# A change to a kernel

A Trainium2 kernel in raw Bass. Each change is traced through the code before it is run; then its result is given, and at the end why.

## The inputs

From the reference program:

~~~python
D_MODEL = 1024
BATCH = 1
SEQ = 2048
DEPTH = 1
DEC_BATCH = 8
DEC_SEQ = 1
PAST_LEN = 16384
PAGE_SIZE = 128
D_MIX = D_MODEL
W_A = D_MIX // 2
W_B = D_MIX - W_A
CHUNK = 128
H_A = 4
P_A = W_A // H_A
GROUP_B = 16
G_B = W_B // GROUP_B
N_STATE = 64
D_IN = 2 * W_A + W_B
N_EXPERTS = 16
N_EXPERT_GROUPS = 4
EXPERTS_PER_GROUP = N_EXPERTS // N_EXPERT_GROUPS
TOP_K = 2
D_FF_EXPERT = D_MODEL // 4
DEEPNORM_ALPHA = (2 * DEPTH) ** 0.25
DEEPNORM_BETA = (8 * DEPTH) ** -0.25
LN_EPS = 1e-5
DT_MIN = 1e-3
DT_MAX = 1e-1
kernel_name = "hymba_gmlp_s5_sharedrouter_moe_step"
~~~

The reference program's inputs, by name, type and shape:

~~~text
x_prompt: float32 [1, 2048, 1024]
x_sample: float32 [8, 1, 1024]
state_ssm_re: float32 [1, 8, 32, 64]
state_ssm_im: float32 [1, 8, 32, 64]
w_in: float32 [1, 1024, 1536]
w_out: float32 [1, 1024, 1024]
ln_v_g: float32 [1, 512]
ln_v_b: float32 [1, 512]
w_s: float32 [1, 4, 128, 128]
b_s: float32 [1, 4, 128]
ssm_a_re: float32 [1, 32, 64]
ssm_a_im: float32 [1, 32, 64]
ssm_log_dt: float32 [1, 32]
ssm_b_re: float32 [1, 32, 64, 16]
ssm_b_im: float32 [1, 32, 64, 16]
ssm_c_re: float32 [1, 32, 16, 64]
ssm_c_im: float32 [1, 32, 16, 64]
ssm_d: float32 [1, 32, 16]
w_glu: float32 [1, 32, 16, 16]
b_glu: float32 [1, 32, 16]
ln1_g: float32 [1, 1024]
ln1_b: float32 [1, 1024]
ln2_g: float32 [1, 1024]
ln2_b: float32 [1, 1024]
w_router: float32 [1024, 16]
router_bias: float32 [16]
w_gate: float32 [1, 16, 1024, 256]
w_up: float32 [1, 16, 1024, 256]
w_down: float32 [1, 16, 256, 1024]
~~~

## The kernel

This version passes the check below. Parts that the changes do not touch are left out, as marked.

~~~python
from contextlib import ExitStack, contextmanager
import concourse.bass as bass
from concourse import mybir
P = 128
F32 = mybir.dt.float32
I32 = mybir.dt.int32
U32 = mybir.dt.uint32
ACT = mybir.ActivationFunctionType
ALU = mybir.AluOpType
AX = mybir.AxisListType.X
D = 1024
KD = D // P
SEQ = 2048
NS = 8
WA = 512
FT = WA // P
HA = 4
G, Q, N = 32, 16, 64
PAIRS = G // 2
L = 16
HALF = L // 2
K = SEQ // L
SUP = 512
NSUP = SEQ // SUP
KS = SUP // L
# ... lines 26 to 46 left out
class Chain:
# ... lines 48 to 61 left out
        self.before, self.per = self.n, per
        self.base, self.n = i * per + self.before, 0
    def leave(self, times):
        assert self.n == self.per, f"{self.n} steps an iteration, not {self.per}"
        self.base, self.n = None, self.before + times * self.per
# ... lines 67 to 69 left out
def hybrid_step(nc, a, o):
    ctx = ExitStack()
    with ctx, nc.allow_non_contiguous_dma(reason="small parameters are laid out by state"):
        KB = 1024
# ... lines 74 to 97 left out
        ident = sb("ident", [P, P])
        ya = sb("ya", [P, FT, SEQ])
# ... lines 100 to 102 left out
        cb_re, cb_im = sb("cb_re", [P, PAIRS, 2, Q]), sb("cb_im", [P, PAIRS, 2, Q])
        k_lag = sb("k_lag", [P, 2, WA])
        xts = sb("xts", [P, KD, NS])
        mixs = sb("mixs", [NS, 2, WA])
# ... lines 107 to 110 left out
        w_xs = sb("w_xs", [P, KD, WA], where=pa)
        xt = sb("xt", [P, KD, SEQ], where=pa)
        pb = Place(nc, base + 80 * KB)
        w_u = sb("w_u", [P, KD, WA], where=pb)
        xin = sb("xin", [P, 4, D], where=pb)
        ust = sb("ust", [P, 4, L, KS], where=pb)
        v_re, v_im = sb("v_re", [P, 4, L, Q], where=pb), sb("v_im", [P, 4, L, Q], where=pb)
        q_mat = sb("q_mat", [P, 2, 2, L, Q], where=pb)
        s_mat = sb("s_mat", [P, 2, 4 * P], where=pb)
# ... lines 120 to 122 left out
        craw = s_mat[:, 0, :].rearrange("p (m t n) -> p m t n", m=2, t=2)
# ... lines 124 to 128 left out
        tv = sb("tv", [P, 4, L * Q], where=pb)
        tq = sb("tq", [P, 4, L * Q], where=pb)
        d_row = sb("d_row", [P, G, Q], where=pb)
        with phase() as ph:
            tp = [ph.enter_context(nc.psum_tensor(f"tp{i}", [P, SUP], F32)) for i in range(2)]
            pxs = [ph.enter_context(nc.psum_tensor(f"pxs{i}", [P, SUP], F32)) for i in range(2)]
            pu = [ph.enter_context(nc.psum_tensor(f"pu{i}", [P, SUP], F32)) for i in range(2)]
            pst = ph.enter_context(nc.psum_tensor("pst", [P, 4 * P], F32))
            pkv = ph.enter_context(nc.psum_tensor("pkv", [P, 2, 2 * Q], F32))
            (id_zero, id_ready, w_xs_in, w_u_in, w_v_in, xs_in, prm_in, b_in, c_in, d_in,
             xt_act, xt_dve, xs_prod, u_prod, xs_out, u_out, c_turned, c_copied, st_prod,
             st_out, kv_prod, kv_out, v_ready, q_ready, par3, sin1, lam_ready, cq_ready, ust_ready,
             dch, ach, gch, xsT_prod, xsT_out, k_stored, d_masked, kz, us_prod, us_out) = sems("""id_zero id_ready w_xs_in w_u_in w_v_in
             xs_in prm_in b_in c_in d_in xt_act xt_dve xs_prod u_prod xs_out
             u_out c_turned c_copied st_prod st_out kv_prod kv_out v_ready q_ready par3 sin1 lam_ready
             cq_ready ust_ready dch ach gch xsT_prod xsT_out k_stored d_masked kz us_prod us_out""")
            load_x = [phase_sem(f"x_loaded{i}") for i in range(4)]
            turned = [phase_sem(f"tile_turned{i}") for i in range(4)]
            ust_stored = [phase_sem(f"ust_stored{i}") for i in range(4)]
            q_stored = [phase_sem(f"q_stored{i}") for i in range(2)]
            s_stored = [phase_sem(f"s_stored{i}") for i in range(2)]
# ... lines 150 to 153 left out
            def _(sp):
                for c in range(4):
                    sp.dma_start(xin[:, c, :], x_rows[c * P:(c + 1) * P, :]).then_inc(load_x[c], 16)
                    if c == 0:
                        sp.dma_start(w_xs[:], w_in[:, :, 2 * WA:3 * WA]).then_inc(w_xs_in, 16)
                sp.dma_start(w_u[:], w_in[:, :, 0:WA]).then_inc(w_u_in, 16)
                def stores(s):
# ... lines 161 to 167 stand in the diff
                    for c in range(4):
                        sp.wait_ge(turned[c], s + 1)
                        sp.dma_start(xin[:, c, :], x_rows[bass.ds((s * 4 + 4 + c) * P, P), :]).then_inc(load_x[c], 16)
                    stores(s)
                stores(NSUP - 1)
                sp.wait_ge(us_prod, 1)
                sp.dma_start(w_xs[:], w_in[:, :, WA:2 * WA]).then_inc(w_v_in, 16)
# ... lines 175 to 177 left out
                for h in range(2):
                    sp.dma_start(k_dram[h * P:(h + 1) * P, :], k_lag[:, h, :]).then_inc(k_stored, 16)
                sp.dma_start(k_dram[2 * P:, :], tv[0:(HALF - 1) * Q].rearrange("p a b -> p (a b)")[:, 0:WA]).then_inc(k_stored, 16)
                sp.wait_ge(k_stored, 64)
                sp.wait_ge(w_v_in, 16)
                for f in range(FT):
                    sp.wait_ge(ust_stored[f], NSUP * 16)
                for b in range(2):
                    sp.wait_ge(s_stored[b], PAIRS // 2 * 16)
                    sp.wait_ge(q_stored[b], PAIRS // 2 * 16)
            @block.gpsimd
            def _(gp):
                gp.memset(ident[:], 0.0).then_inc(id_zero, 1)
                gp.wait_ge(id_zero, 1)
                gp.affine_select(out=ident[:], in_=ident[:], compare_op=ALU.not_equal, fill=1.0, base=0,
# ... lines 193 to 204 left out
                gp.wait_ge(cq_ready, 1)
                lag_re = p_re[:, 1:L + 1, :].rearrange("p d c -> p c d")
                lag_im = p_im[:, 1:L + 1, :].rearrange("p d c -> p c d")
                def q_pair(pair, b):
                    sh = [P, L, Q]
                    lr = lag_re[:, pair, :].unsqueeze(2).broadcast_to(sh)
                    li = lag_im[:, pair, :].unsqueeze(2).broadcast_to(sh)
                    cr = c_re[:, pair, :].unsqueeze(1).broadcast_to(sh)
                    cn = c_ni[:, pair, :].unsqueeze(1).broadcast_to(sh)
                    t = [tq[:, k, :].rearrange("p (d q) -> p d q", q=Q) for k in range(4)]
                    for k, (x, y) in enumerate([(cr, lr), (cn, li), (cn, lr), (cr, li)]):
# ... lines 216 to 224 left out
                with gp.Fori(0, PAIRS // 2 - 1) as i:
# ... lines 226 to 231 left out
                    ch.leave(PAIRS // 2 - 1)
            @block.scalar
            def _(act):
# ... lines 235 to 241 left out
                for m, name in enumerate(("ssm_c_re", "ssm_c_im")):
                    for t in range(2):
                        for h in range(2):
                            act.dma_start(craw[:, m, t, h * N:(h + 1) * N],
# ... lines 246 to 251 stand in the diff
                act.wait_ge(c_turned, 1)
                pc = pst[:, :].rearrange("p (m c) -> p m c", m=2)
                nc.scalar.copy(c_re[:].rearrange("p a b -> p (a b)"), pc[:, 0, :]).then_inc(c_copied, 1)
# ... lines 255 to 269 stand in the diff
            def _(dve):
# ... lines 271 to 276 stand in the diff
                def exp(out, x, k, r, whole):
                    ch(v.tensor_scalar(k, x, 1.4426950408889634, ROUND, ALU.mult, ALU.add))
                    ch(v.tensor_scalar(k, k, -ROUND, None, ALU.add))
                    ch(v.tensor_scalar(k, k, -126.0, 127.0, ALU.max, ALU.min))
# ... lines 281 to 299 left out
                for part in (TWO_PI_HI, TWO_PI_MID, TWO_PI_LO):
                    ch(v.scalar_tensor_tensor(ang, T[8], -part, ang, ALU.mult, ALU.add))
# ... lines 302 to 307 left out
                for part, pw in ((0, p_re), (1, p_im)):
                    ch.mark(v.tensor_tensor(pw[:, 1, :], T[4], unit[:, part, :], ALU.mult))
# ... lines 310 to 313 left out
                while have < L:
# ... lines 315 to 334 left out
                for k, (x, y) in enumerate([(nr, are), (ni, aim), (ni, are), (nr, aim)]):
# ... lines 336 to 345 left out
                for k, (x, y) in enumerate([(zr, braw[:, 0]), (zi, braw[:, 1]), (zr, braw[:, 1]), (zi, braw[:, 0])]):
# ... lines 347 to 353 left out
                for src, dst in ((c_re, cb_re), (c_ni, cb_im)):
# ... lines 355 to 357 left out
                v.memset(tm[:, 2, :], 0.0).then_inc(cq_ready, 1)
                def v_pair(pair, b):
                    sh = [P, L, Q]
                    lr, li = (x[:, pair, :].unsqueeze(2).broadcast_to(sh) for x in (lv_re, lv_im))
                    br, bi = (x[:, pair, :].unsqueeze(1).broadcast_to(sh) for x in (bb_re, bb_im))
                    t = [tv[:, k, :].rearrange("p (d q) -> p d q", q=Q) for k in range(4)]
                    for k, (x, y) in enumerate([(lr, br), (li, bi), (lr, bi), (li, br)]):
                        ch.mark(v.tensor_tensor(t[k], x, y, ALU.mult))
# ... lines 366 to 398 stand in the diff
                dve.wait_ge(kv_out, PAIRS)
                ch(v.tensor_tensor(k_lag[96:P, 1, :], k_lag[96:P, 1, :],
                                   d_row[96:P].rearrange("p g q -> p (g q)"), ALU.add))
                ch(v.memset(tv[:], 0.0))
                v.memset(tm[:, 2, :], 0.0).then_inc(kz, 1)
            @block.tensor
# ... lines 405 to 410 stand in the diff
                        mm = t.transpose(pst[:, (2 * m + h) * P:(2 * m + h + 1) * P], craw[:, m, h, :], ident[:])
                mm.then_inc(c_turned, 1)
                pe.wait_ge(xs_in, 16)
                for k in range(KD):
                    mm = t.transpose(tp[0][:, k * NS:(k + 1) * NS], xsin[:, k * P:(k + 1) * P], ident[0:NS, 0:NS])
# ... lines 416 to 468 stand in the diff
                        mm = t.matmul(banks[0][0:NS, :], xts[:, k, :], w[:, k, :], start=(k == 0), stop=(k == KD - 1))
                    mm.then_inc(us_prod, 1)
        pc = Place(nc, base + 80 * KB)
        cos_k, sin_k = sb("cos_k", [P, PAIRS, K], where=pc), sb("sin_k", [P, PAIRS, K], where=pc)
        us1 = sb("us1", [P, G, NS], where=Place(nc, Place.END - G * NS * 4))
        toep = sb("toep", [P, L, WA], where=pc)
        with phase() as ph:
# ... lines 476 to 481 left out
            vg = sb("vg", [P, 4, WA], where=pt)
            vn = sb("vn", [P, 4, WA], where=pt)
            wsr = vg[:, 3, :].rearrange("p (h m) -> p h m", h=HA)
            gt = k_lag
# ... lines 486 to 493 left out
            gs_row, bs8 = mixs[:, 1, :], sb("bs8", [NS, WA], where=pt)
            w00 = sb("w00", [NS, 2, HA], where=pt)
            pv = [ph.enter_context(nc.psum_tensor(f"pv{i}", [P, WA], F32)) for i in range(2)]
# ... lines 497 to 499 left out
            psv = ph.enter_context(nc.psum_tensor("psv", [NS, WA], F32))
# ... lines 501 to 509 left out
            def _(sp):
# ... lines 511 to 513 left out
                sp.dma_start(gs_row, bass.AP(tensor=a["ln_v_g"].tensor, offset=0, ap=[[0, NS], [1, WA]])).then_inc(smp_in, 16)
                sp.dma_start(bs8[:], bass.AP(tensor=a["ln_v_b"].tensor, offset=0, ap=[[0, NS], [1, WA]])).then_inc(smp_in, 16)
# ... lines 516 to 518 left out
                for j in range(L):
                    sp.dma_start(toep[:, j, :], k_dram[(L - 1 - j) * Q:(L - 1 - j) * Q + P, :]).then_inc(toep_in, 16)
# ... lines 521 to 523 left out
                sp.wait_ge(toep_in, L * 16)
# ... lines 525 to 546 left out
            def _(act):
                act.wait_ge(w_turned, 1)
                nc.scalar.copy(wst[:], pw[:, :, :]).then_inc(w_copied, 1)
                def gelus(i, first):
                    for b in range(4):
# ... lines 552 to 554 left out
                        nc.scalar.activation(vg[:, b, :], pv[b % 2][:, :], ACT.Gelu_apprx_tanh).then_inc(v_gelu, 1)
# ... lines 556 to 560 left out
                nc.scalar.activation(vg[0:NS, 0, :], psv[:, :], ACT.Gelu_apprx_tanh).then_inc(vs_gelu, 1)
            @block.vector
            def _(dve):
# ... lines 564 to 629 left out
                def gate_tile(c, b):
# ... lines 631 to 635 left out
                    part = ya[:, :, bass.ds(c * P, P)]
                    v.tensor_tensor(part, gt[:, b % 2, :].rearrange("p (h l) -> p h l", h=HA), part, ALU.mult).then_inc(gated, 1)
# ... lines 638 to 658 left out
                v.tensor_tensor(mixs[:, 0, :], gt[0:NS, 1, :], us[:, 0, :], ALU.mult).then_inc(mixa_set, 1)
                dve.wait_ge(w_turned, 2)
                v.tensor_copy(mixs_t[:, 0:FT, :], pmt[:, :].rearrange("p (f s) -> p f s", s=NS)).then_inc(mixa_set, 1)
# ... lines 662 to 697 left out
        yb = sb("yb", [P, FT, SEQ], where=Place(nc, base))
        w_out = sb("w_out", [P, KD, D], where=Place(nc, base + 32 * KB))
        w_out_in = nc.alloc_semaphore("w_out_in")
        with phase() as ph:
# ... lines 702 to 714 left out
            sg = sb("sg", [P, 2, SUP], where=ps_)
# ... lines 716 to 718 left out
            ys_row = sb("ys_row", [NS, WA], where=ps_)
# ... lines 720 to 722 left out
            wglu = sb("wglu", [P, FT, Q], where=pt)
            wbd = k_lag[:, 0, :].rearrange("p (f g q) -> p f g q", f=FT, g=8)
            bglu = sb("bglu", [P, FT], where=pt)
            d8 = k_lag[0:NS, 1, :]
            yts = sb("yts", [P, 2, FT, NS], where=pt)
            pst = [ph.enter_context(nc.psum_tensor(f"p_state{i}", [P, 2, P + NS], F32)) for i in range(2)]
            py = [[ph.enter_context(nc.psum_tensor(f"p_y{i}{g}", [P, 2, L, Q], F32)) for g in range(2)] for i in range(2)]
            ptr = [ph.enter_context(nc.psum_tensor(f"p_turn{i}", [P, 4, P], F32)) for i in range(2)]
            pgl = [py[1][g][:].rearrange("p g j q -> p (g j q)") for g in range(2)]
            (wg_in, wg_set, col_in, s_prod, y_prod, w_rot, h_set, bus_set, y_gelu, y_turned, yb_set,
             glu_prod, glu_sig, glu_set, cdch, h0_in, h0_turned, h0_set, hs_set, ys_prod, ys_set, ys_gelu, ys_turned,
             ys_copied, gs_prod, gs_sig, mix_set, st_turned, st_copied, out_stored, fin_set, fin_turned,
             fin_copied, v_zero) = sems("""wg_in wg_set c_col_in s_prod y_prod w_rot h_set bus_set
             y_gelu y_turned yb_set glu_prod glu_sig glu_set cdch h0_in h0_turned h0_set hs_set ys_prod ys_set ys_gelu
             ys_turned ys_copied gs_prod gs_sig mix_set st_turned st_copied out_stored fin_set fin_turned fin_copied
# ... lines 738 to 743 left out
            def _(sp):
                def u_view(pair, h, g):
                    return u_dram[bass.ds((pair * 2 + g) * Q, Q), h * HALF:(h + 1) * HALF, :].rearrange("q j k -> j q k")
                def load(pair, b):
                    for h in range(2):
                        for g in range(2):
                            sp.dma_start(umat[:, b, h, g, 0:K], u_view(pair, h, g)).then_inc(pair_in[b], 16)
                    sp.dma_start(umat[:, b, 1, :, K:K + NS], us1[:, bass.ds(pair * 2, 2), :]).then_inc(pair_in[b], 16)
                    sp.dma_start(sq[:, b], sq_dram[pair]).then_inc(pair_in[b], 16)
                for b in range(PS):
                    load(b, b)
                with sp.Fori(0, PAIRS // PS - 1) as i:
# ... lines 756 to 766 stand in the diff
                sp.wait_ge(st_copied, 8)
                sp.dma_start(o["re_sample"][0].rearrange("s g n -> s (g n)"), h_rows[:, 0, :]).then_inc(out_stored, 16)
                sp.dma_start(o["im_sample"][0].rearrange("s g n -> s (g n)"), h_rows[:, 1, :]).then_inc(out_stored, 16)
                sp.wait_ge(out_stored, 64)
            @block.gpsimd
            def _(gp):
                gp.dma_start(wglu[:], bass.AP(tensor=a["w_glu"].tensor, offset=0,
                             ap=[[Q, P], [P * Q, FT], [1, Q]])).then_inc(wg_in, 16)
                gp.dma_start(bglu[:], bass.AP(tensor=a["b_glu"].tensor, offset=0, ap=[[1, P], [P, FT]])).then_inc(col_in, 16)
                gp.dma_start(d8, bass.AP(tensor=a["ssm_d"].tensor, offset=0, ap=[[0, NS], [1, WA]])).then_inc(col_in, 16)
                gp.wait_ge(wg_in, 16)
                gp.tensor_copy(wbd, wglu[:].unsqueeze(2).broadcast_to([P, FT, 8, Q])).then_inc(wg_set, 1)
                gp.wait_ge(wg_set, 1)
                gp.affine_select(out=wbd, in_=wbd, compare_op=ALU.is_ge, fill=0.0, base=0,
                                 pattern=[[0, FT], [-Q, 8], [0, Q]], channel_multiplier=1).then_inc(wg_set, 1)
                gp.wait_ge(wg_set, 2)
                gp.affine_select(out=wbd, in_=wbd, compare_op=ALU.is_ge, fill=0.0, base=Q - 1,
                                 pattern=[[0, FT], [Q, 8], [0, Q]], channel_multiplier=-1).then_inc(wg_set, 1)
            @block.scalar
            def _(act):
                def quad(i):
                    for b in range(4):
                        act.wait_ge(y_prod, i * 4 + b + 1)
                        for g in range(2):
                            nc.scalar.activation(ytok[:, :, 2 * b + g, :], py[b % 2][g][:, 0],
                                                 ACT.Gelu_apprx_tanh).then_inc(y_gelu, 1)
                    for j in range(4):
                        act.wait_ge(y_turned, i * 4 + j + 1)
                        nc.scalar.copy(yb[:, i, :].rearrange("p (k j) -> p j k", j=L)[:, 4 * j:4 * j + 4, :],
# ... lines 796 to 811 stand in the diff
                                         bias=bglu[:, f:f + 1]).then_inc(gs_sig, 1)
            @block.vector
            def _(dve):
                v = nc.vector
# ... lines 816 to 819 left out
                def scan_pair(pair, b, first):
                    dve.wait_ge(s_prod, pair + 1)
                    c, s = cos_k[:, pair, :], sin_k[:, pair, :]
                    sr, si = pst[b][:, 0, 0:K], pst[b][:, 1, 0:K]
                    t = [rot[:, k, :] for k in range(8)]
                    for k, (x, y) in enumerate([(c, sr), (s, si), (c, si), (s, sr)]):
                        ch.mark(v.tensor_tensor(t[k], x, y, ALU.mult))
                    v.tensor_copy(bus[:, :, pair, :], pst[b][:, :, K:K + NS]).then_inc(bus_set, 1)
# ... lines 828 to 831 left out
                    dve.wait_ge(w_rot, pair + 1)
                    decay = r16[:, pair:pair + 1] if isinstance(pair, int) else r16[:, bass.ds(pair, 1)]
# ... lines 834 to 837 left out
                    for k, (x, y) in enumerate([(c, t[6]), (s, t[7]), (c, t[7]), (s, t[6])]):
                        ch.mark(v.tensor_tensor(t[k], x, y, ALU.mult))
                    ch.settle()
                    if not first:
                        dve.wait_ge(y_prod, pair - 1)
# ... lines 843 to 845 left out
                    dve.wait_ge(h_set, pair + 1)
                    fp = fin[:, :, pair:pair + 1] if isinstance(pair, int) else fin[:, :, bass.ds(pair, 1)]
# ... lines 848 to 850 left out
                with dve.Fori(1, PAIRS // 2) as i:
                    ch.enter(i - 1, 26)
                    for b in range(2):
                        scan_pair(i * 2 + b, b, False)
                    ch.leave(PAIRS // 2 - 1)
# ... lines 856 to 861 stand in the diff
                              .rearrange("p (r c s) -> p r c s", r=2, c=PAIRS)).then_inc(h0_set, 1)
                dve.wait_ge(h0_set, 1)
                sh = [P, PAIRS, NS]
                lr, li = (x[:, 1, :].unsqueeze(2).broadcast_to(sh) for x in (p_re, p_im))
                for k, (x, y) in enumerate([(lr, h0[:, 0]), (li, h0[:, 1]), (lr, h0[:, 1]), (li, h0[:, 0])]):
# ... lines 867 to 874 left out
                ch(v.tensor_tensor(ys_row[:], d8, us[:, 1, :], ALU.mult))
                dve.wait_ge(ys_prod, 1)
                v.tensor_tensor(ys_row[:], psy[:, :], ys_row[:], ALU.add).then_inc(ys_set, 1)
                for n in range(8):
# ... lines 879 to 888 stand in the diff
            def _(pe):
                t = nc.tensor
                def states(pair, slot, first, count):
                    b = slot % 2
                    pe.wait_ge(pair_in[slot], count * 96)
                    if not first:
                        pe.wait_ge(w_rot, pair - 1)
                        pe.wait_ge(bus_set, pair - 1)
                    for r in range(2):
                        for g in range(2):
                            lhs = [smat[:, slot, h, r, g * N:(g + 1) * N] for h in range(2)]
                            dst = pst[b][g * N:(g + 1) * N, r, :]
# ... lines 901 to 904 left out
                def outputs(pair, slot, first):
                    b = slot % 2
                    if not first:
                        pe.wait_ge(y_gelu, pair * 2 - 2)
                    for g in range(2):
                        dst = py[b][g][:, 0]
                        col = (pair * 2 + g) * Q
                        t.matmul(dst, umat[:, slot, 0, g, 0:K], toep[:, :, bass.ds(col, Q)], start=True, stop=False)
                        t.matmul(dst[:, HALF:L, :], umat[:, slot, 1, g, 0:K], toep[:, 0:HALF, bass.ds(col, Q)],
                                 start=False, stop=False)
                    pe.wait_ge(h_set, pair + 1)
# ... lines 916 to 920 left out
                    mm.then_inc(y_prod, 1)
                def quad(i, first, last):
                    for b in range(4):
                        if not (last and b == 3):
# ... lines 925 to 927 left out
                    for j in range(L):
                        if j % 4 == 0 and not (first and j < 8):
                            pe.wait_ge(yb_set, i * 4 + j // 4 - 1)
                        mm = t.transpose(ptr[j // 4 % 2][:, j % 4, :], ytok[:, j].rearrange("p g q -> p (g q)"), ident[:])
# ... lines 932 to 935 left out
                with pe.Fori(1, QUADS - 1) as i:
                    quad(i, False, False)
                quad(QUADS - 1, False, True)
                pe.wait_ge(fin_set, 1)
                pe.wait_ge(yb_set, 4 * QUADS)
# ... lines 941 to 946 stand in the diff
                    for c in range(PAIRS):
                        mm = t.transpose(flat[:, (r * PAIRS + c) * NS:(r * PAIRS + c + 1) * NS],
                                         h_rows[:, r, c * P:(c + 1) * P], ident[0:NS, 0:NS])
                mm.then_inc(h0_turned, 1)
                pe.wait_ge(hs_set, 2)
                for c in range(PAIRS):
                    dst = psy[:, c * 2 * Q:(c + 1) * 2 * Q]
                    t.matmul(dst, h0[:, 0, c, :], cb_re[:, c].rearrange("p h q -> p (h q)"), start=True, stop=False)
                    mm = t.matmul(dst, h0[:, 1, c, :], cb_im[:, c].rearrange("p h q -> p (h q)"), start=False, stop=True)
                mm.then_inc(ys_prod, 1)
                pe.wait_ge(fin_copied, 1)
                for n in range(8):
                    if n >= 2:
                        pe.wait_ge(st_copied, n - 1)
                    for c in range(4):
                        mm = t.transpose(ptr[n % 2][0:NS, c, :], h0[:, n // 4, (n % 4) * 4 + c, :], ident[:])
                    mm.then_inc(st_turned, 1)
                pe.wait_ge(ys_gelu, 1)
# ... lines 965 to 977 stand in the diff
                                  yts[:, 0, f, :], start=True, stop=True)
                mm.then_inc(gs_prod, 1)
        TILES = CH + 1
        late = Place(nc, base + 150 * KB)
        scores = sb("scores", [P, TILES, E], where=late)
        w_slots = sb("w_slots", [P, 4, 3 * KD * FF], where=Place(nc, base + 53 * KB))
        with phase() as ph:
# ... lines 985 to 989 left out
            x1t = sb("x1t", [P, 2, KD, P], where=pt)
            mixt = sb("mixt", [P, 2, KD, P], where=pt)
            g1_row, b1_row = sb("g1_row", [P, D], where=pt), sb("b1_row", [P, D], where=pt)
            w_r = sb("w_r", [P, KD, E], where=pt)
# ... lines 994 to 998 left out
            po = [[ph.enter_context(nc.psum_tensor(f"p_out{i}{n}", [P, SUP], F32)) for n in range(2)] for i in range(2)]
# ... lines 1000 to 1009 left out
            def _(sp):
# ... lines 1011 to 1021 left out
                with sp.Fori(0, CH // 2 - 1) as i:
                    for b in range(2):
                        sp.wait_ge(z_set, i * 4 + 2 * b + 2)
                        sp.dma_start(xres[:, b, :], a["x_prompt"][0, bass.ds((i * 2 + 2 + b) * P, P), :]).then_inc(xres_in[b], 16)
# ... lines 1026 to 1040 left out
            def _(gp):
# ... lines 1042 to 1044 left out
                def copies(c, b, first):
# ... lines 1046 to 1048 left out
                    gp.tensor_copy(mixt[:, b, 0:FT], ya[:, :, cols]).then_inc(mix_copied, 1)
                    gp.tensor_copy(mixt[:, b, FT:KD], yb[:, :, cols]).then_inc(mix_copied, 1)
# ... lines 1051 to 1063 left out
            def _(act):
                def tile(c, b, half, n=P):
# ... lines 1066 to 1072 left out
                    nc.scalar.copy(x1t[:, b, 0:4, 0:n], ptr[0][:, :, 0:n]).then_inc(x1t_act, 1)
# ... lines 1074 to 1088 left out
            def _(dve):
# ... lines 1090 to 1113 left out
                def turn(c, b, first=False, n=P):
                    dve.wait_ge(x1_turned, c + 1)
                    if not first:
                        dve.wait_ge(r_prod, c - 1)
                    v.tensor_copy(x1t[:, b, 4:8, 0:n], ptr[1][:, :, 0:n]).then_inc(x1t_dve, 1)
# ... lines 1119 to 1136 left out
            def _(pe):
# ... lines 1138 to 1147 left out
                def turn(c, b, first, n=P):
                    pe.wait_ge(x1_set, c + 1)
                    if not first:
                        pe.wait_ge(x1t_act, c)
                        pe.wait_ge(x1t_dve, c)
                    for k in range(KD):
                        mm = t.transpose(ptr[k // 4][:, k % 4, 0:n], x1[0:n, b, k * P:(k + 1) * P], ident[0:n, 0:n])
                    mm.then_inc(x1_turned, 1)
# ... lines 1156 to 1163 left out
                pe.wait_ge(w_out_in, 16)
# ... lines 1165 to 1195 left out
        with phase() as ph:
# ... lines 1197 to 1262 left out
            def _(gp):
# ... lines 1264 to 1284 left out
                def gather(i, b, first):
# ... lines 1286 to 1288 left out
                    gp.tensor_copy(gi[:, b:b + 1], g_idx[:, bass.ds(i, 1)]).then_inc(gi_set, 1)
# ... lines 1290 to 1293 left out
                def add(i, b, first):
                    if not first:
                        gp.wait_ge(added, i * 16)
                    gp.tensor_copy(si[:, b:b + 1], s_idx[:, bass.ds(i, 1)]).then_inc(si_set, 1)
# ... lines 1298 to 1317 left out
            def _(dve):
# ... lines 1319 to 1421 left out
                def turn(i, b):
                    dve.wait_ge(x_turned, i + 1)
                    v.tensor_copy(xgt[:, b, 4:8, :], pt_x[1][:, :, :]).then_inc(xt_dve, 1)
# ... lines 1425 to 1433 left out
                def result(i, b, first):
# ... lines 1435 to 1437 left out
                    v.tensor_copy(yo[:, b, SUP:D], pd[1][:, :]).then_inc(yo_dve, 1)
# ... lines 1439 to 1457 left out
            def _(act):
                def turn(i):
                    act.wait_ge(x_turned, i + 1)
                def turn_b(i, b):
                    act.wait_ge(x_turned, i + 1)
                    nc.scalar.copy(xgt[:, b, 0:4, :], pt_x[0][:, :, :]).then_inc(xt_act, 1)
# ... lines 1464 to 1472 left out
                def result(i, b, first):
# ... lines 1474 to 1476 left out
                    nc.scalar.copy(yo[:, b, 0:SUP], pd[0][:, :]).then_inc(yo_act, 1)
# ... lines 1478 to 1488 left out
            def _(pe):
# ... lines 1490 to 1508 left out
                def turn(i, b, first):
                    pe.wait_ge(xg_in[b], (i - b) * (16 // GS) + 16)
                    if not first:
                        pe.wait_ge(xt_act, i)
                        pe.wait_ge(xt_dve, i)
                    for k in range(KD):
                        mm = t.transpose(pt_x[k // 4][:, k % 4, :], xg[:, b, k:D:KD], ident[:])
                    mm.then_inc(x_turned, 1)
                def gate_up(i, b, first):
# ... lines 1518 to 1520 left out
                    pe.wait_ge(xt_act, i + 1)
                    pe.wait_ge(xt_dve, i + 1)
# ... lines 1523 to 1566 left out
        with phase() as ph:
# ... lines 1568 to 1581 left out
            def _(sp):
# ... lines 1583 to 1586 left out
                with sp.Fori(0, CH // SL - 1) as i:
                    for b in range(SL):
                        sp.wait_ge(out_set, i * SL + b + 1)
                        sp.dma_start(zi[:, b, :], acc_dram[bass.ds((i * SL + SL + b) * P, P), :]).then_inc(acc_in[b], 16)
# ... lines 1591 to 1593 left out
            def _(act):
                with act.Fori(0, CH // SL) as i:
                    for b in range(SL):
                        act.wait_ge(out_set, i * SL + b + 1)
                        act.dma_start(o["y_prompt"][0, bass.ds((i * SL + b) * P, P), :], zo[:, b, :]).then_inc(y_stored[b], 16)
# ... lines 1599 to 1614 left out
            def _(dve):
                v = nc.vector
                ch = Chain(dve, gdch)
                def norm(c, b, turn, n=P):
                    dve.wait_ge(acc_in[b], (turn + 1) * 16)
# ... lines 1620 to 1627 left out
                    if not (isinstance(turn, int) and turn == 0):
                        dve.wait_ge(y_stored[b], turn * 16)
# ... lines 1630 to 1656 left out
~~~

## The check

Each version is built for the chip and then run in the instruction-level simulator with its race detector on. The run must end, and the outputs must be finite and agree with the reference within bounds. A version can fail by a data race, a semaphore race, a deadlock, NaN or inf, wrong values, a read of memory that it has not written, or a refusal by the build. The simulator fills memory that was never written with NaN and refuses most reads of bytes that still belong to an earlier tile.

## Change 1, to the kernel above

~~~diff
--- before.py
+++ after.py
@@ -161,7 +161,6 @@
                     for f in range(FT):
                         sp.wait_ge(xs_out, s * FT + f + 1)
                         sp.dma_start(u_dram[f * P:(f + 1) * P, :, bass.ds(s * KS, KS)], ust[:, f]).then_inc(ust_stored[f], 16)
-                    for f in range(4):
                         sp.wait_ge(st_out, s * 4 + f + 1)
                         sp.dma_start(sq_dram[s * 4 + f, :, 0, :], s_mat[:, f % 2, :]).then_inc(s_stored[f % 2], 16)
                 with sp.Fori(0, NSUP - 1) as s:
@@ -246,6 +245,16 @@
                                           bass.AP(tensor=a[name].tensor, offset=(t * 16 + h) * Q * N,
                                                   ap=[[2 * Q * N, 8], [N, Q], [1, N]])).then_inc(c_in, 16)
                 act.dma_start(xsin[:], a["x_sample"][:, 0, :]).then_inc(xs_in, 16)
+                def turned_x(s, c):
+                    act.wait_ge(turned[c], s + 1)
+                    nc.scalar.copy(xt[:, 0:4, bass.ds(s * SUP + c * P, P)],
+                                   tp[0][:, :].rearrange("p (k n) -> p k n", k=4)).then_inc(xt_act, 1)
+                def u_tile(s, f):
+                    act.wait_ge(u_prod, s * FT + f + 1)
+                    nc.scalar.activation(ya[:, f, bass.ds(s * SUP, SUP)], pu[f % 2][:, :],
+                                         ACT.Gelu_apprx_tanh).then_inc(u_out, 1)
+                for c in range(4):
+                    turned_x(0, c)
                 act.wait_ge(par3, 2)
                 nc.scalar.activation(unit[:, 1, :], tm[:, 6, :], ACT.Sin).then_inc(sin1, 1)
                 nc.scalar.activation(unit[:, 0, :], tm[:, 7, :], ACT.Sin).then_inc(sin1, 1)
@@ -255,15 +264,19 @@
                 nc.scalar.mul(c_ni[:].rearrange("p a b -> p (a b)"), pc[:, 1, :], -1.0).then_inc(c_copied, 1)
                 act.wait_ge(xsT_prod, 1)
                 nc.scalar.copy(xts[:], tp[0][:, 0:KD * NS].rearrange("p (k n) -> p k n", n=NS)).then_inc(xsT_out, 1)
-                with act.Fori(0, NSUP) as s:
-                    for c in range(4):
-                        act.wait_ge(turned[c], s + 1)
-                        nc.scalar.copy(xt[:, 0:4, bass.ds(s * SUP + c * P, P)],
-                                       tp[0][:, :].rearrange("p (k n) -> p k n", k=4)).then_inc(xt_act, 1)
+                for f in range(2):
+                    u_tile(0, f)
+                for f in range(2):
+                    turned_x(1, f)
+                for f in range(2, 4):
+                    u_tile(0, f)
+                    turned_x(1, f)
+                with act.Fori(1, NSUP - 1) as s:
                     for f in range(FT):
-                        act.wait_ge(u_prod, s * FT + f + 1)
-                        nc.scalar.activation(ya[:, f, bass.ds(s * SUP, SUP)], pu[f % 2][:, :],
-                                             ACT.Gelu_apprx_tanh).then_inc(u_out, 1)
+                        u_tile(s, f)
+                        turned_x(s + 1, f)
+                for f in range(FT):
+                    u_tile(NSUP - 1, f)
                 act.wait_ge(us_prod, 2)
                 nc.scalar.activation(us[:, 0, :], pu[0][0:NS, :], ACT.Gelu_apprx_tanh).then_inc(us_out, 1)
             @block.vector
@@ -271,6 +284,12 @@
                 v = nc.vector
                 ch = Chain(dve, dch)
                 T = [tm[:, k, :] for k in range(16)]
+                def turned_x(s, c):
+                    dve.wait_ge(turned[c], s + 1)
+                    v.tensor_copy(xt[:, 4:8, bass.ds(s * SUP + c * P, P)],
+                                  tp[1][:, :].rearrange("p (k n) -> p k n", k=4)).then_inc(xt_dve, 1)
+                for c in range(4):
+                    turned_x(0, c)
                 are, aim, dt, ad, ang = prm[:, 0, :], prm[:, 1, :], T[0], T[1], T[5]
                 ch(v.memset(cb_re[:], 0.0))
                 ch(v.memset(cb_im[:], 0.0))
@@ -366,33 +385,51 @@
                     ch.settle()
                     v.tensor_tensor(v_re[:, b], t[0], t[1], ALU.subtract).then_inc(v_ready, 1)
                     v.tensor_tensor(v_im[:, b], t[2], t[3], ALU.add).then_inc(v_ready, 1)
-                def super_tile(s, first):
-                    for c in range(4):
-                        dve.wait_ge(turned[c], s + 1)
-                        v.tensor_copy(xt[:, 4:8, bass.ds(s * SUP + c * P, P)],
-                                      tp[1][:, :].rearrange("p (k n) -> p k n", k=4)).then_inc(xt_dve, 1)
+                def xs_tile(s, f, first):
+                    dve.wait_ge(xs_prod, s * FT + f + 1)
+                    if not first:
+                        dve.wait_ge(ust_stored[f], s * 16)
+                    v.tensor_copy(ust[:, f].rearrange("p j k -> p k j"),
+                                  pxs[f % 2][:, :].rearrange("p (k j) -> p k j", j=L)).then_inc(xs_out, 1)
+                def v_tile(s, f, first):
+                    if not first or f:
+                        dve.wait_ge(v_ready, s * 8 + 2 * f)
+                    v_pair(s * 4 + f, f)
+                def results(s, f, first):
+                    b = f % 2
+                    dve.wait_ge(st_prod, s * 4 + f + 1)
+                    if not first or f > 1:
+                        dve.wait_ge(s_stored[b], (s * 2 + f // 2) * 16)
+                    v.tensor_copy(s_mat[:, b, :], pst[:, :]).then_inc(st_out, 1)
+                    dve.wait_ge(kv_prod, s * 4 + f + 1)
+                    v.tensor_copy(k_lag[:, :, bass.ds((s * 4 + f) * 2 * Q, 2 * Q)], pkv[:, :, :]).then_inc(kv_out, 1)
+                def super_tile(s, last):
                     for f in range(FT):
-                        dve.wait_ge(xs_prod, s * FT + f + 1)
-                        if not first:
-                            dve.wait_ge(ust_stored[f], s * 16)
-                        v.tensor_copy(ust[:, f].rearrange("p j k -> p k j"),
-                                      pxs[f % 2][:, :].rearrange("p (k j) -> p k j", j=L)).then_inc(xs_out, 1)
-                        if not first or f:
-                            dve.wait_ge(v_ready, s * 8 + 2 * f)
-                        v_pair(s * 4 + f, f)
-                    for f in range(4):
-                        b = f % 2
-                        dve.wait_ge(st_prod, s * 4 + f + 1)
-                        if not first or f > 1:
-                            dve.wait_ge(s_stored[b], (s * 2 + f // 2) * 16)
-                        v.tensor_copy(s_mat[:, b, :], pst[:, :]).then_inc(st_out, 1)
-                        dve.wait_ge(kv_prod, s * 4 + f + 1)
-                        v.tensor_copy(k_lag[:, :, bass.ds((s * 4 + f) * 2 * Q, 2 * Q)], pkv[:, :, :]).then_inc(kv_out, 1)
-                super_tile(0, True)
-                with dve.Fori(1, NSUP) as s:
+                        v_tile(s, f, False)
+                        xs_tile(s, f, False)
+                        if not last:
+                            turned_x(s + 1, f)
+                        results(s, f, False)
+                for f in range(2):
+                    xs_tile(0, f, True)
+                for f in range(2):
+                    turned_x(1, f)
+                for f in range(2):
+                    v_tile(0, f, True)
+                for f in range(2, FT):
+                    xs_tile(0, f, True)
+                    turned_x(1, f)
+                    v_tile(0, f, True)
+                    if f == 2:
+                        results(0, 0, True)
+                        results(0, 1, True)
+                results(0, 2, True)
+                results(0, 3, True)
+                with dve.Fori(1, NSUP - 1) as s:
                     ch.enter(s - 1, 16)
                     super_tile(s, False)
-                    ch.leave(NSUP - 1)
+                    ch.leave(NSUP - 2)
+                super_tile(NSUP - 1, True)
                 dve.wait_ge(us_prod, 1)
                 v.tensor_copy(us[:, 1, :], pxs[0][0:NS, :]).then_inc(us_out, 1)
                 dve.wait_ge(d_masked, 1)
@@ -405,6 +442,52 @@
             def _(pe):
                 t = nc.tensor
                 pe.wait_ge(id_ready, 1)
+                def turn(s, c, first):
+                    pe.wait_ge(load_x[c], s * 16 + 16)
+                    for h in range(2):
+                        if not first or c:
+                            pe.wait_ge((xt_act, xt_dve)[h], s * 4 + c)
+                        for k in range(4):
+                            kk = 4 * h + k
+                            mm = t.transpose(tp[h][:, k * P:(k + 1) * P], xin[:, c, kk * P:(kk + 1) * P], ident[:])
+                    mm.then_inc(turned[c], 1)
+                def project(s, f, first):
+                    if f == 0:
+                        pe.wait_ge(xt_act, s * 4 + 4)
+                        pe.wait_ge(xt_dve, s * 4 + 4)
+                    for w, banks, prod, out in ((w_xs, pxs, xs_prod, xs_out), (w_u, pu, u_prod, u_out)):
+                        if first and f == 0:
+                            pe.wait_ge(w_xs_in if w is w_xs else w_u_in, 16)
+                        if not first or f > 1:
+                            pe.wait_ge(out, s * FT + f - 1)
+                        for k in range(KD):
+                            mm = t.matmul(banks[f % 2][:, :], w[:, k, f * P:(f + 1) * P],
+                                          xt[:, k, bass.ds(s * SUP, SUP)], start=(k == 0), stop=(k == KD - 1))
+                        mm.then_inc(prod, 1)
+                def pair_mats(s, f, first):
+                    pair = s * 4 + f
+                    pe.wait_ge(v_ready, s * 8 + 2 * f + 2)
+                    if not first or f:
+                        pe.wait_ge(st_out, s * 4 + f)
+                    for h in range(2):
+                        for m, vm in enumerate((v_re, v_im)):
+                            win = vm[:, f].rearrange("p d q -> p (d q)")[:, h * P:(h + 1) * P]
+                            mm = t.transpose(pst[:, (2 * h + m) * P:(2 * h + m + 1) * P], win, ident[:])
+                    mm.then_inc(st_prod, 1)
+                    if first and f == 0:
+                        pe.wait_ge(cq_ready, 1)
+                    if not first or f:
+                        pe.wait_ge(kv_out, s * 4 + f)
+                    for h in range(2):
+                        for m, (vm, cm) in enumerate(((v_re, cb_re), (v_im, cb_im))):
+                            win = vm[:, f].rearrange("p d q -> p (d q)")[:, h * P:(h + 1) * P]
+                            mm = t.matmul(pkv[:, h, :], win, cm[:, pair].rearrange("p h q -> p (h q)"),
+                                          start=(m == 0), stop=(m == 1))
+                    mm.then_inc(kv_prod, 1)
+                for c in range(4):
+                    turn(0, c, True)
+                project(0, 0, True)
+                project(0, 1, True)
                 pe.wait_ge(c_in, 128)
                 for m in range(2):
                     for h in range(2):
@@ -416,53 +499,24 @@
                 mm.then_inc(xsT_prod, 1)
                 pe.wait_ge(xsT_out, 1)
                 pe.wait_ge(c_copied, 2)
-                def super_tile(s, first):
-                    for c in range(4):
-                        pe.wait_ge(load_x[c], s * 16 + 16)
-                        for h in range(2):
-                            if not first or c:
-                                pe.wait_ge((xt_act, xt_dve)[h], s * 4 + c)
-                            for k in range(4):
-                                kk = 4 * h + k
-                                mm = t.transpose(tp[h][:, k * P:(k + 1) * P], xin[:, c, kk * P:(kk + 1) * P], ident[:])
-                        mm.then_inc(turned[c], 1)
-                    pe.wait_ge(xt_act, s * 4 + 4)
-                    pe.wait_ge(xt_dve, s * 4 + 4)
-                    if first:
-                        pe.wait_ge(w_xs_in, 16)
+                turn(1, 0, False)
+                turn(1, 1, False)
+                project(0, 2, True)
+                turn(1, 2, False)
+                pair_mats(0, 0, True)
+                pair_mats(0, 1, True)
+                project(0, 3, True)
+                turn(1, 3, False)
+                pair_mats(0, 2, True)
+                pair_mats(0, 3, True)
+                with pe.Fori(1, NSUP - 1) as s:
                     for f in range(FT):
-                        for w, banks, prod, out in ((w_xs, pxs, xs_prod, xs_out), (w_u, pu, u_prod, u_out)):
-                            if first and f == 0 and w is w_u:
-                                pe.wait_ge(w_u_in, 16)
-                            if not first or f > 1:
-                                pe.wait_ge(out, s * FT + f - 1)
-                            for k in range(KD):
-                                mm = t.matmul(banks[f % 2][:, :], w[:, k, f * P:(f + 1) * P],
-                                              xt[:, k, bass.ds(s * SUP, SUP)], start=(k == 0), stop=(k == KD - 1))
-                            mm.then_inc(prod, 1)
-                    for f in range(4):
-                        pair = s * 4 + f
-                        pe.wait_ge(v_ready, s * 8 + 2 * f + 2)
-                        if not first or f:
-                            pe.wait_ge(st_out, s * 4 + f)
-                        for h in range(2):
-                            for m, vm in enumerate((v_re, v_im)):
-                                win = vm[:, f].rearrange("p d q -> p (d q)")[:, h * P:(h + 1) * P]
-                                mm = t.transpose(pst[:, (2 * h + m) * P:(2 * h + m + 1) * P], win, ident[:])
-                        mm.then_inc(st_prod, 1)
-                        if first and f == 0:
-                            pe.wait_ge(cq_ready, 1)
-                        if not first or f:
-                            pe.wait_ge(kv_out, s * 4 + f)
-                        for h in range(2):
-                            for m, (vm, cm) in enumerate(((v_re, cb_re), (v_im, cb_im))):
-                                win = vm[:, f].rearrange("p d q -> p (d q)")[:, h * P:(h + 1) * P]
-                                mm = t.matmul(pkv[:, h, :], win, cm[:, pair].rearrange("p h q -> p (h q)"),
-                                              start=(m == 0), stop=(m == 1))
-                        mm.then_inc(kv_prod, 1)
-                super_tile(0, True)
-                with pe.Fori(1, NSUP) as s:
-                    super_tile(s, False)
+                        project(s, f, False)
+                        turn(s + 1, f, False)
+                        pair_mats(s, f, False)
+                for f in range(FT):
+                    project(NSUP - 1, f, False)
+                    pair_mats(NSUP - 1, f, False)
                 for w, banks, out in ((w_xs, pxs, xs_out), (w_u, pu, u_out)):
                     pe.wait_ge(out, NSUP * FT)
                     for k in range(KD):
@@ -756,11 +810,11 @@
                     for b in range(PS):
                         sp.wait_ge(y_prod, i * PS + b + 1)
                         load(i * PS + PS + b, b)
-                sp.wait_ge(y_prod, PAIRS)
-                sp.dma_start(w_out[:], a["w_out"][0].rearrange("(k p) n -> p k n", p=P)).then_inc(w_out_in, 16)
                 sp.wait_ge(y_turned, 4 * QUADS)
                 sp.dma_start(h_rows[:, 0, :], a["state_ssm_re"][0].rearrange("s g n -> s (g n)")).then_inc(h0_in, 16)
                 sp.dma_start(h_rows[:, 1, :], a["state_ssm_im"][0].rearrange("s g n -> s (g n)")).then_inc(h0_in, 16)
+                sp.wait_ge(y_prod, PAIRS)
+                sp.dma_start(w_out[:], a["w_out"][0].rearrange("(k p) n -> p k n", p=P)).then_inc(w_out_in, 16)
                 sp.wait_ge(fin_copied, 1)
                 sp.dma_start(o["re_prompt"][0, 0].rearrange("(c g) n -> c (g n)", g=2), fin_t[:, 0, :]).then_inc(out_stored, 16)
                 sp.dma_start(o["im_prompt"][0, 0].rearrange("(c g) n -> c (g n)", g=2), fin_t[:, 1, :]).then_inc(out_stored, 16)
@@ -796,16 +850,16 @@
                                        ptr[j % 2][:, :, :]).then_inc(yb_set, 1)
                 with act.Fori(0, QUADS) as i:
                     quad(i)
-                act.wait_ge(ys_set, 1)
-                nc.scalar.activation(mixs[:, 1, :], ys_row[:, 0:WA], ACT.Gelu_apprx_tanh).then_inc(ys_gelu, 1)
-                act.wait_ge(ys_turned, 1)
-                nc.scalar.copy(yts[:, 0], pst[1][:, 0, 0:FT * NS].rearrange("p (f s) -> p f s", s=NS)).then_inc(ys_copied, 1)
                 act.wait_ge(col_in, 32)
                 for n in range(4 * FT):
                     act.wait_ge(glu_prod, n + 1)
                     if n >= 2:
                         act.wait_ge(glu_set, n - 1)
                     nc.scalar.activation(sg[:, n % 2, :], pgl[n % 2], ACT.Sigmoid, bias=bglu[:, n // 4:n // 4 + 1]).then_inc(glu_sig, 1)
+                act.wait_ge(ys_set, 1)
+                nc.scalar.activation(mixs[:, 1, :], ys_row[:, 0:WA], ACT.Gelu_apprx_tanh).then_inc(ys_gelu, 1)
+                act.wait_ge(ys_turned, 1)
+                nc.scalar.copy(yts[:, 0], pst[1][:, 0, 0:FT * NS].rearrange("p (f s) -> p f s", s=NS)).then_inc(ys_copied, 1)
                 act.wait_ge(gs_prod, 1)
                 for f in range(FT):
                     nc.scalar.activation(yts[:, 1, f, :], pst[1][:, 0, 64 + f * NS:64 + (f + 1) * NS], ACT.Sigmoid,
@@ -856,6 +910,10 @@
                 v.memset(rot[:, 0, :], 0.0).then_inc(fin_set, 1)
                 dve.wait_ge(fin_turned, 1)
                 v.tensor_copy(fin_t[:], ptr[0][0:PAIRS, 0:2, :]).then_inc(fin_copied, 1)
+                for n in range(4 * FT):
+                    dve.wait_ge(glu_sig, n + 1)
+                    part = yb[:, n // 4, (n % 4) * SUP:(n % 4 + 1) * SUP]
+                    v.tensor_tensor(part, part, sg[:, n % 2, :], ALU.mult).then_inc(glu_set, 1)
                 dve.wait_ge(bus_set, PAIRS)
                 dve.wait_ge(h0_turned, 1)
                 v.tensor_copy(h0[:], ptr[1][:, :, :].rearrange("p a b -> p (a b)")[:, 0:2 * PAIRS * NS]
@@ -879,10 +937,6 @@
                     dve.wait_ge(st_turned, n + 1)
                     v.tensor_copy(h_rows[:, n // 4, (n % 4) * 512:(n % 4 + 1) * 512],
                                   ptr[n % 2][0:NS].rearrange("p a b -> p (a b)")).then_inc(st_copied, 1)
-                for n in range(4 * FT):
-                    dve.wait_ge(glu_sig, n + 1)
-                    part = yb[:, n // 4, (n % 4) * SUP:(n % 4 + 1) * SUP]
-                    v.tensor_tensor(part, part, sg[:, n % 2, :], ALU.mult).then_inc(glu_set, 1)
                 dve.wait_ge(gs_sig, FT)
                 v.tensor_tensor(mixs_t[:, FT:KD, :], yts[:, 0], yts[:, 1], ALU.mult).then_inc(mix_set, 1)
             @block.tensor
@@ -941,6 +995,13 @@
                 for r in range(2):
                     mm = t.transpose(ptr[0][0:PAIRS, r, :], fin[:, r, :], ident[:])
                 mm.then_inc(fin_turned, 1)
+                pe.wait_ge(wg_set, 3)
+                for n in range(4 * FT):
+                    if n >= 2:
+                        pe.wait_ge(glu_sig, n - 1)
+                    f = n // 4
+                    t.matmul(pgl[n % 2], wbd[:, f].rearrange("p g q -> p (g q)"), yb[:, f, (n % 4) * SUP:(n % 4 + 1) * SUP],
+                             start=True, stop=True).then_inc(glu_prod, 1)
                 pe.wait_ge(h0_in, 32)
                 flat = ptr[1][:, :, :].rearrange("p a b -> p (a b)")
                 for r in range(2):
@@ -965,13 +1026,6 @@
                 for f in range(FT):
                     mm = t.transpose(pst[1][:, 0, f * NS:(f + 1) * NS], mixs[:, 1, f * P:(f + 1) * P], ident[0:NS, 0:NS])
                 mm.then_inc(ys_turned, 1)
-                pe.wait_ge(wg_set, 3)
-                for n in range(4 * FT):
-                    if n >= 2:
-                        pe.wait_ge(glu_sig, n - 1)
-                    f = n // 4
-                    t.matmul(pgl[n % 2], wbd[:, f].rearrange("p g q -> p (g q)"), yb[:, f, (n % 4) * SUP:(n % 4 + 1) * SUP],
-                             start=True, stop=True).then_inc(glu_prod, 1)
                 pe.wait_ge(ys_copied, 1)
                 for f in range(FT):
                     mm = t.matmul(pst[1][:, 0, 64 + f * NS:64 + (f + 1) * NS], wbd[:, f].rearrange("p g q -> p (g q)"),
~~~

### Trace

1. Hunks, in order.
- SP `stores`: one loop instead of two; `ust`, `s_mat`, `xs_out`, `st_out`.
- ACT: helpers; tile 0 copies (`tp[0]` to `xt`) move ahead of the Sin; the loop splits into prologue, `Fori(1, 3)` and tail.
- DVE: tile 0 copies from `tp[1]` move ahead of the parameter work; `super_tile` is interleaved; `ch.leave(NSUP - 2)`.
- PE: `turn`, `project`, `pair_mats` interleaved; tile 0 turned and half projected before the C and x_sample transposes.
- Third phase, SP: the `w_out` load goes behind the `h_rows` loads.
- Third phase, ACT, DVE and PE: the GLU loop moves ahead of the sample path; `pgl`, `sg`, `yb`, `wbd`.

2. SP merge. The order is now xs_out 1, st_out 1, xs_out 2, st_out 2, and so on. Can DVE need a later store first? `results(0, 2)` waits `s_stored[0]` >= 16, which follows st_out 1; `results(0, 3)` waits `s_stored[1]` >= 16, after st_out 2. `results(1, 0)` waits 32, from the store behind st_out 3. `xs_tile(1, f)` waits `ust_stored[f]` >= 16, and SP reaches all of those without anything from tile 1's results. No cycle.

3. PE start. `turn(0, 0)` waits load_x 16; `turn(0, c)` waits xt_act and xt_dve >= c. ACT reaches `turned_x(0, c)` after issuing its DMAs, DVE at once. `project(0, 0)` waits both at 4, then w_xs_in and w_u_in, which SP sends with no wait. Banks pxs[0], pu[0], pxs[1] and pu[1] are fresh.

4. Is `tp[0]` free for the x_sample transposes? PE has passed xt_act >= 4, so ACT's four reads are complete. ACT then waits xsT_prod, copies and raises xsT_out; PE waits xsT_out before `turn(1, 0)`. `pst` holds the C transposes until `c_copied` 2, also waited.

5. Can the parameter chain lock? DVE gives par3 after the tile 0 copies; ACT gives sin1 afterwards; PE gives c_turned once c_in reaches 128 (8 DMAs), issued before ACT's first wait on `turned`. DVE needs c_copied for cb, and ACT delivers it without waiting on DVE beyond par3. The chain is acyclic in the printed lines.

6. Tile 0 and 1 prologue. PE: turn(1,0), turn(1,1), project(0,2), turn(1,2), pairs 0 and 1, project(0,3), turn(1,3), pairs 2 and 3.
- turn(1,1) needs xt_act and xt_dve 5: ACT does u_tile 0 and 1, then turned_x(1,0); DVE does xs_tile 0 and 1, then turned_x(1,0). Projects 0 and 1 are already issued.
- project(0,2) needs xs_out and u_out 1. turn(1,2) needs 6, before any `v_tile`.
- pair_mats(0,0) needs v_ready 2. pair_mats(0,1) needs st_out 1 and kv_out 1 from results(0,0); DVE first passes xs_prod 3 and turned_x(1,2), both supplied earlier by PE, and v_tile(0,2), which waits only for DVE's own v_ready.
- project(0,3) needs xs_out 2; turn(1,3) needs 7; pair 2 needs v_ready 6, st_out 2.
SP loads tile 1 once each `turned[c]` is 1, ahead of `stores(0)`. The prologue closes.

7. Middle trip, s=1. project(1,0) waits xt_act 8 and xs_out 3, so pxs[0]'s f=2 reader is done. turn(2,0) waits load_x[0] >= 48: SP issues it in its trip 1 after turned >= 2 and stores(0), which needs st_out 4 and no PE work of s=1. For s=2, load 64 follows stores(1), satisfied by DVE's s=1. Tail: s=3 turns nothing, and pair 15 waits st_out 15. Tiles 2 and 3 are turned in trips 1 and 2, so every column of `xt` is written before its project.

8. Does `v_tile(1, 0)` overwrite `v_re[:, 0]` while PE reads it? DVE has waited kv_prod 4 in results(0,3), and the Trainium skill says matmuls complete in program order. In trip s, results(s-1, f) has likewise waited for every pair of the previous tile. For `tv`, `dve.wait_ge(v_ready, s * 8 + 2 * f)` covers the last reads.

9. Chain count: each `v_pair` marks 4 steps, so four make 16. `Fori(1, 3)` has 2 trips, `ch.leave(2)`; enter uses s-1 = 0, 1. The tail then numbers from before+32, which agrees.

10. `xin[:, c]` is reloaded only after `turned[c]`; xt tile s+1 lies in other columns than tile s. New copies use the same operand forms on ACT and DVE, PSUM to SBUF fp32. `pst`, `pkv` still have one writer and one ordered reader.

11. Does an early write hit a shared buffer? `craw` lies in `s_mat[:, 0]`, rewritten only by results(0,0) after st_prod 1, behind the C transposes. One order has been lost: xs_prod 1 no longer implies that `xsin` was transposed. If `xsin` shared bytes with `ust`, xs_tile(0,0) would race. The placement of `xsin` is in lines left out; likewise for anything laid over `xt`. Nothing printed shows such an overlap.

12. Third phase, SP. `h_rows` loads keep y_turned 16; `w_out` now waits that plus y_prod 16, so its start is only later. Its bytes, base+32 to base+64 KiB, are separate from `yb`.

13. GLU start. PE has yb_set 16 before it. pgl[1] and pgl[0] are py[1] banks, last read by ACT Gelus that precede the yb_set copies on the strict-FIFO ACT queue and that y_turned depended on. `wbd` has wg_set 3. ACT waits col_in 32.

14. GLU loop. n=0,1: no back waits. n=2: PE waits glu_sig 1, ACT waits glu_set 1. n=15: glu_sig 14, glu_set 14. DVE n waits glu_sig n+1, after matmul n read that `yb` part, so the in-place multiply is safe. DVE enters after fin_copied, whose transposes precede the GLU on PE: no lock.

15. After it, h0_in, h0_turned, hs_set 2, ys_prod, ys_set, ys_gelu, ys_turned, ys_copied, gs_prod and gs_sig run in matching order on PE, DVE and ACT. ptr[1] was read last before yb_set 16. If `psy` lies in a py[1] bank, hs_set follows DVE's glu_sig 16, so GLU reads are over.

16. Does `sg` now collide with `h_rows`? Before the change sg slots 0 and 1 could already be written while SP stored `h_rows`, with no wait between; such an overlap would have been a race then. Whether `sg` covers `bus` cannot be read, since the placement is left out.

17. Weighing: no lock, missing wait or wrong count in the printed lines. The riskiest new access is the x_sample transpose into `tp[0]` between tiles 0 and 1, closed by `pe.wait_ge(xt_act, s * 4 + 4)` and `pe.wait_ge(xsT_out, 1)`. The residual risk is a hidden overlay of `xsin` or of a parameter buffer, a race. The forecast is a pass.

Verdict before the run: it passes the check (chance of passing: 80 in 100).

### Result

The version passed the check.

## Why change 1 passed

A near version deadlocked:

~~~text
DeadlockException: Deadlock detected!
simulate(): machine quiescent with 6 timeline(s) still parked — deadlock:
  Core 0: DVE waits for SP, SP waits for DVE.
  The program has branches, so an instruction said to be still to come may never run.
  Core 0: DVE is stuck at I-949 (TensorCopy, kernel.py:404): s_stored0 (Sem153) is 32 and must be >= 48. SP I-177 (DMACopy, kernel.py:166) adds 16 on each pass of its loop, and SP is stuck in that loop at I-7676; 3 more instructions would add to it.
[cut]
~~~

From that version to this one:

~~~diff
--- before.py
+++ after.py
@@ -162,5 +162,4 @@
                         sp.wait_ge(xs_out, s * FT + f + 1)
                         sp.dma_start(u_dram[f * P:(f + 1) * P, :, bass.ds(s * KS, KS)], ust[:, f]).then_inc(ust_stored[f], 16)
-                    for f in range(4):
                         sp.wait_ge(st_out, s * 4 + f + 1)
                         sp.dma_start(sq_dram[s * 4 + f, :, 0, :], s_mat[:, f % 2, :]).then_inc(s_stored[f % 2], 16)
~~~

The change makes DVE run `results(s, f, False)` inside the same `f` loop as `xs_tile`, so the store of a state result is needed before the tile's later `ust` copies exist. The tightest place is `results(1, 2)`. It waits for `s_stored[0]` at (1·2 + 1)·16 = 48. Tile 0 supplies only 32, from pairs 0 and 2; the rest is the store of pair 4.

In the passing version one loop in `stores` alternates the two stores. SP waits for `xs_out` 5, stores, waits for `st_out` 5, and issues pair 4's store. DVE has given both counts in `f` = 0, so 48 arrives.

The near version has the separate line `for f in range(4):`. There SP must first pass `xs_out` 8, which `xs_tile(1, 3)` gives only after `results(1, 2)`. DVE has raised `xs_out` to 7 and waits for SP; SP waits for DVE. The message shows this: `s_stored0` "is 32 and must be >= 48", "DVE waits for SP, SP waits for DVE". It does not name SP's wait; `xs_out` 8 is the likely one, by count.

The deciding rule comes from the code: SP's waits block in program order, so a store that DVE waits for must not stand behind an SP wait for a count that DVE raises only after that wait.

The trace in hindsight. The forecast was right. The deciding place is step 2, which examined the merged loop but stopped too early: it counted `results(0, 2)`, `results(0, 3)` and `results(1, 0)`, whose waits of 16, 16 and 32 are met by tile 0's stores. The wait for 48 in `results(1, 2)` was not counted, nor did step 7 count it. It is the first that needs a store of its own tile before that tile's last `ust` copy; `results(0, 2)` also needs a store of its own tile, but only after `xs_tile(0, 3)`. "No cycle" holds, but the reasons given would not have told this version from the near one.

One clause of step 10 is false as written: `pst` has two readers, since ACT reads the C transposes from it before DVE reads the state results. The wait on `c_copied`, which step 4 names, orders them, so the conclusion stands. Steps 11 and 16 rested on left-out placements of `xsin` and `sg`; the pass settles both doubts for the simulator's race detector, and says nothing of the chip.

To carry over. When a consumer's loops are interleaved while a store queue waits on its counts, check that no store the consumer waits for stands behind a queue wait for a count that it raises only after that wait, and count the first middle trip's wait that needs a store from that same trip.
